# A change to a kernel

A Trainium2 kernel in Tile. Each change is traced through the code before it is run; then its result is given, and at the end why.

## The inputs

From the reference program:

~~~python
D_MODEL = 1024
BATCH = 1
SEQ = 256
DEPTH = 2
HEAD_DIM = 64
BLOCK = 128
A_GROUPS = ((128, 1), (512, 4), (2048, 16))
A_HEADS = 12
A_W = A_HEADS * HEAD_DIM
B_Q_HEADS = 16
B_KV_HEADS = 2
B_WINDOW = 128
B_QW = B_Q_HEADS * HEAD_DIM
B_KVW = B_KV_HEADS * HEAD_DIM
C_HEADS = 8
C_KEY_DIM = 64
C_VAL_DIM = 128
C_CHUNK = 128
C_QK = C_HEADS * C_KEY_DIM
C_V = C_HEADS * C_VAL_DIM
N_BRANCH = 3
D_FF = 2816
ROPE_THETA = 10000.0
LN_EPS = 1e-5
ALPHA = (2.0 * DEPTH) ** 0.25
BETA = (8.0 * DEPTH) ** -0.25
IN_SPLITS = (A_W, A_W, A_W, A_W, A_W, A_W, A_W, A_W, A_W, B_QW, B_KVW, B_KVW, C_QK, C_QK, C_V, C_V, N_BRANCH * D_MODEL)
V_COLS = (2, 5, 8, 11, 14)
IN_COLS = sum(IN_SPLITS)
kernel_name = 'hybrid_dilated_swa_retention_macaron_deepnorm'
_drawn_inputs = setup_inputs
def setup_inputs(seed: int = 0) -> dict:
    key = jax.random.key(seed)
    ks = jax.random.split(key, 20)
    f32 = jnp.float32
    def nrm(k, shape, scale):
        return jax.random.normal(k, shape, f32) * scale
    x = jax.random.normal(ks[0], (BATCH, SEQ, D_MODEL), f32)
    offsets = jax.random.randint(ks[1], (BATCH, 1), 0, 4096, dtype=jnp.int32)
    positions = (jnp.arange(SEQ, dtype=jnp.int32)[None, :] + offsets).astype(jnp.int32)
    col_scale = jnp.concatenate([jnp.full((n,), BETA if i in V_COLS else 1.0, f32) for i, n in enumerate(IN_SPLITS)])
    w_in = nrm(ks[2], (DEPTH, D_MODEL, IN_COLS), D_MODEL ** -0.5) * col_scale
    gate_bias = nrm(ks[3], (DEPTH, N_BRANCH * D_MODEL), 0.02)
    attn_sinks = nrm(ks[4], (DEPTH, B_Q_HEADS), 0.5)
    w_proj_a = nrm(ks[5], (DEPTH, A_W, D_MODEL), BETA * A_W ** -0.5)
    w_proj_b = nrm(ks[6], (DEPTH, B_QW, D_MODEL), BETA * B_QW ** -0.5)
    w_proj_c = nrm(ks[7], (DEPTH, C_V, D_MODEL), BETA * C_V ** -0.5)
    w_out = nrm(ks[8], (DEPTH, D_MODEL, D_MODEL), BETA * D_MODEL ** -0.5)
    ffn1_up = nrm(ks[9], (DEPTH, D_MODEL, 2 * D_FF), D_MODEL ** -0.5)
    ffn1_down = nrm(ks[10], (DEPTH, D_FF, D_MODEL), BETA * D_FF ** -0.5)
    ffn2_up = nrm(ks[11], (DEPTH, D_MODEL, 2 * D_FF), D_MODEL ** -0.5)
    ffn2_down = nrm(ks[12], (DEPTH, D_FF, D_MODEL), BETA * D_FF ** -0.5)
    ln1_g = 1.0 + nrm(ks[13], (DEPTH, D_MODEL), 0.02)
    ln1_b = nrm(ks[14], (DEPTH, D_MODEL), 0.02)
    ln2_g = 1.0 + nrm(ks[15], (DEPTH, D_MODEL), 0.02)
    ln2_b = nrm(ks[16], (DEPTH, D_MODEL), 0.02)
    ln3_g = 1.0 + nrm(ks[17], (DEPTH, D_MODEL), 0.02)
    ln3_b = nrm(ks[18], (DEPTH, D_MODEL), 0.02)
    return {'x': x, 'positions': positions, 'w_in': w_in, 'gate_bias': gate_bias, 'attn_sinks': attn_sinks,
            'w_proj_a': w_proj_a, 'w_proj_b': w_proj_b, 'w_proj_c': w_proj_c, 'w_out': w_out,
            'ffn1_up': ffn1_up, 'ffn1_down': ffn1_down, 'ffn2_up': ffn2_up, 'ffn2_down': ffn2_down,
            'ln1_g': ln1_g, 'ln1_b': ln1_b, 'ln2_g': ln2_g, 'ln2_b': ln2_b, 'ln3_g': ln3_g, 'ln3_b': ln3_b}
def setup_inputs(seed=0):
    import zlib
    import numpy as np
    out = dict(_drawn_inputs(seed))
    spreads = {}
    factors = {'gate_bias': 64.0, 'attn_sinks': 25.19, 'w_proj_a': 4.295, 'w_proj_b': 4.003}
    for name, (base, spread) in spreads.items():
        noise = np.random.default_rng([zlib.crc32(name.encode()), seed]).standard_normal(out[name].shape)
        drawn = base * np.exp(spread * noise) if base else spread * noise
        out[name] = __import__('jax').numpy.asarray(drawn.astype(out[name].dtype))
    for name, factor in factors.items():
        out[name] = (out[name] * factor).astype(out[name].dtype)
    return out
~~~

## The kernel

This version passes the check below.

~~~python
import math
from collections import deque
from contextlib import ExitStack
import numpy as np
import concourse.bass as bass
import concourse.tile as tile
from concourse import mybir
F32 = mybir.dt.float32
F32R = mybir.dt.float32r
BF16 = mybir.dt.bfloat16
I32 = mybir.dt.int32
AF = mybir.ActivationFunctionType
OP = mybir.AluOpType
PS = bass.MemoryType.PSUM
S, D, DEPTH, DFF = 256, 1024, 2, 2816
NA, HB, HC = 12, 16, 8
ALPHA = float(np.float32((2.0 * DEPTH) ** 0.25))
EPS = float(np.float32(1e-5))
NEG = -1e30
AW = 768
OFF_QB = 9 * AW
OFF_KB = OFF_QB + 1024
OFF_CQ = OFF_KB + 256
OFF_CK = OFF_CQ + 512
OFF_CV = OFF_CK + 512
OFF_CG = OFF_CV + 1024
OFF_G = OFF_CG + 1024
NEAR_ORDER = np.concatenate([np.arange(r, 128, 4) for r in range(4)])
HEAD_ORDER = np.array([16 * (n // 32) + n % 16 + 32 * (n % 32 // 16) for n in range(64)])
SWAP = [i ^ 16 for i in range(32)]
def up_cols(j):
    return np.concatenate([np.arange(256 * j, 256 * j + 256), DFF + np.arange(256 * j, 256 * j + 256)])
def a_cols(part, s):
    return part * AW + 256 * s + np.arange(256)
def roped(cols):
    return cols.reshape(-1, 64)[:, HEAD_ORDER].reshape(-1)
def mixer_chunks():
    out = []
    for n in range(2):
        out.append(("cv", n, OFF_CV + 512 * n + np.arange(512)))
    out.append(("cq", 0, roped(OFF_CQ + np.arange(512))))
    out.append(("ck", 0, roped(OFF_CK + np.arange(512))))
    for n in range(2):
        out.append(("bq", n, roped(OFF_QB + 512 * n + np.arange(512))))
    out.append(("bkv", 0, np.concatenate([roped(OFF_KB + np.arange(128)), OFF_KB + 128 + np.arange(128), a_cols(2, 0)])))
    for n in range(2):
        out.append(("cg", n, OFF_CG + 512 * n + np.arange(512)))
    aqk = lambda s, g: out.append(("aqk", (s, g), np.concatenate([roped(a_cols(3 * g, s)), roped(a_cols(3 * g + 1, s))])))
    for s in range(3):
        for g in range(3):
            aqk(s, g)
        if s == 1:
            out.append(("av0", 0, np.concatenate([a_cols(2, 1), a_cols(2, 2)])))
        out.append(("avf", s, np.concatenate([a_cols(5, s), a_cols(8, s)])))
    return out
def k_groups(kt):
    r = kt % 4
    return ([(0, r)] if r else []) + [(k, 4) for k in range(r, kt, 4)]
def plan():
    out = []
    std = lambda n: 512 * n + np.arange(512)
    def ffn(w):
        for j in range(11):
            out.append((w + "_up", "up", j, up_cols(j), 8))
        for n in range(2):
            out.append((w + "_down", "down", n, std(n), 22))
    ffn("ffn1")
    for kind, arg, cols in mixer_chunks():
        out.append(("w_in", kind, arg, cols, 8))
    gate = lambda b, n: out.append(("w_in", "gate", (b, n), OFF_G + 1024 * b + std(n), 8))
    proj = lambda b, n, w, kt: out.append((w, "proj", (b, n), std(n), kt))
    for n in range(2):
        gate(1, n)
    for n in range(2):
        proj(1, n, "w_proj_b", 8)
    for b, w, kt in ((2, "w_proj_c", 8), (0, "w_proj_a", 6)):
        for n in range(2):
            gate(b, n)
            proj(b, n, w, kt)
    for n in range(2):
        out.append(("w_out", "out", n, std(n), 8))
    ffn("ffn2")
    return out
def unit_order():
    p = plan()
    units = [(c, k, n) for c, (_, _, _, _, kt) in enumerate(p) for k, n in k_groups(kt)]
    return p, units
def masks():
    i = np.arange(256)
    near = 128 + NEAR_ORDER[:, None] - i
    far = np.arange(128)[:, None] % 64 - i[:64]
    d = i[128:, None] - i
    ok = [(near >= 0) & (near <= 128), far >= 0, (far >= 0) & (far % 4 == 0), (d >= 0) & (d <= 127)]
    return np.ascontiguousarray(np.where(np.concatenate(ok, axis=1), 0.0, NEG).astype(np.float32))
def decay():
    f = np.float32
    h = np.arange(HC, dtype=f)
    lg = np.log1p(-np.exp2(f(-5.0) - h))
    i = np.arange(256, dtype=f)
    rel = i[None, :] - np.arange(128, dtype=f)[:, None]
    t = np.exp(lg[:, None, None] * np.maximum(rel, f(0.0)))
    t = np.where(rel >= 0, t, f(0.0)) * f(0.125)
    return np.ascontiguousarray(t.transpose(1, 0, 2)).astype(f)
class Kernel:
    PREP = 3
    STAGE = 3
    SLABS = 8
    def __init__(self, ctx, tc, a):
        self.tc, self.nc, self.a = tc, tc.nc, a
        self.ctx = ctx
        pool = lambda n, **k: ctx.enter_context(tc.tile_pool(name=n, **k))
        self.per = pool("per", bufs=1)
        self.wst = pool("wst", bufs=self.STAGE)
        self.whl = pool("whl", bufs=4)
        self.sml = pool("sml", bufs=4)
        self.acc = pool("acc", bufs=3, space=PS)
        self.pt = pool("pt", bufs=1, space=PS)
        self.p1 = pool("p1", bufs=1, space=PS)
        self.tasks, self.fresh = [[], []], []
        self.pairs = []
        self.room = {"pair": 0, "quad": 0}
        self.waiting = deque()
        self.now = 0
    def start(self, gen):
        self.fresh.append(gen)
    def queue(self, gen, kind):
        self.waiting.append((self.now + 2, gen, kind))
    def step(self, gens):
        alive = []
        for g in gens:
            try:
                next(g)
                alive.append(g)
            except StopIteration:
                pass
        return alive
    def tick(self, half):
        self.pairs = self.step(self.pairs)
        alive = self.step(self.tasks[half])
        kind = self.waiting and self.waiting[0][0] <= self.now and self.waiting[0][2]
        if kind and (half == 1 if kind == "two" else self.now >= self.room[kind]):
            g = self.waiting.popleft()[1]
            next(g)
            (alive if kind == "two" else self.pairs).append(g)
            if kind != "two":
                self.room = {k: self.now + (8 if kind == "pair" else 14) for k in self.room}
        self.tasks[half] = alive + self.fresh
        self.fresh = []
        self.now += 1
    def busy(self):
        return self.waiting or self.fresh or self.pairs or self.tasks[0] or self.tasks[1]
    def drain(self):
        while self.busy():
            self.tick(0)
            self.tick(1)
    def build_units(self):
        self.chunks, self.units = [], []
        off = 0
        for l in range(DEPTH):
            p, us = unit_order()
            base = len(self.chunks)
            for c, (w, kind, arg, cols, kt) in enumerate(p):
                self.chunks.append(dict(layer=l, gemm=w, kind=kind, arg=arg, kt=kt, left=[0, 0], ps=[None, None],
                                        idx=c))
            for c, k, n in us:
                self.units.append((base + c, k, n, off))
                off += 128 * n * 512
        for c, k, n, _ in self.units:
            self.chunks[c]["left"][0] += 1
            self.chunks[c]["left"][1] += 1
        self.dma_next = 0
        self.hi_next = self.lo_next = 0
        self.staged, self.ready = {}, {}
    def dma_until(self, u):
        while self.dma_next <= min(u, len(self.units) - 1):
            _, _, n, off = self.units[self.dma_next]
            t = self.wst.tile([128, 4, 512], F32, name="ws")
            w = self.a["w"]
            src = bass.AP(tensor=w.tensor, offset=w.offset + off, ap=[[n * 512, 128], [1, n * 512]])
            self.nc.sync.dma_start(t[:, :n].rearrange("p k n -> p (k n)"), src)
            self.staged[self.dma_next] = t
            self.dma_next += 1
    def dma_early(self, v, k):
        _, _, n, off = self.units[v]
        if k == 0:
            self.staged[v] = self.wst.tile([128, 4, 512], F32, name="ws")
            self.ready[v] = tuple(self.whl.tile([128, 4, 512], F32R, name=x) for x in ("wh", "wl"))
            self.dma_next = self.hi_next = self.lo_next = v + 1
        w = self.a["w"]
        self.nc.sync.dma_start(self.staged[v][:, k], bass.AP(tensor=w.tensor, offset=w.offset + off + 512 * k,
                                                             ap=[[n * 512, 128], [1, 512]]))
    def split_early(self, v, ks):
        for k in ks:
            self.split(*(x[:, k] for x in self.ready[v]), self.staged[v][:, k])
        if k == 3:
            self.dma_until(v + self.STAGE)
    def hi_until(self, u):
        while self.hi_next <= min(u, len(self.units) - 1):
            v = self.hi_next
            n = self.units[v][2]
            self.dma_until(v)
            wh = self.whl.tile([128, 4, 512], F32R, name="wh")
            wl = self.whl.tile([128, 4, 512], F32R, name="wl")
            self.ready[v] = (wh, wl)
            self.nc.scalar.activation(wh[:, :n], self.staged[v][:, :n], AF.Copy)
            self.hi_next += 1
    def lo_until(self, u):
        self.hi_until(u)
        while self.lo_next <= min(u, len(self.units) - 1):
            v = self.lo_next
            n = self.units[v][2]
            ws = self.staged.pop(v)
            wh, wl = self.ready[v]
            self.nc.vector.tensor_tensor(wl[:, :n], ws[:, :n], wh[:, :n].bitcast(F32), op=OP.subtract)
            self.lo_next += 1
            self.dma_until(v + self.STAGE)
    def mm_unit(self, u, t, mid=None, tick=False):
        nc = self.nc
        c, k0, n, _ = self.units[u]
        ch = self.chunks[c]
        if ch["ps"][t] is None:
            ch["ps"][t] = self.acc.tile([128, 512], F32, name="acc")
        ps = ch["ps"][t]
        wh, wl = self.ready[u]
        if k0 == 0 and t == 0:
            if ch["kind"] == "avf" and ch["arg"] == 2:
                assert self.b_done == 4
                self.queue_yT(1, 8)
            elif ch["kind"] == "proj" and ch["arg"] == (1, 1):
                self.queue_yT(2, 8)
            elif ch["kind"] == "gate" and ch["arg"] == (0, 0):
                self.drain()
                self.queue_yT(0, 6)
        ch["left"][t] -= 1
        parts = self.parts(ch, t)
        for i, (c0, c1, f) in enumerate(parts):
            for k in range(n):
                if mid and k == n // 2:
                    mid()
                pairs = f(k0 + k, wh[:, k], wl[:, k])
                for j, (a, b) in enumerate(pairs):
                    first = k0 + k == 0 and i == 0 and j == 0
                    last = ch["left"][t] == 0 and k == n - 1 and j == 2
                    nc.tensor.matmul(ps[:, c0:c1], a, b, start=first, stop=last, skip_group_check=len(parts) > 1)
        if tick:
            self.tick(t)
        if ch["left"][t] == 0:
            getattr(self, "done_" + ch["kind"])(ch, t, ps)
            ch["ps"][t] = None
    def parts(self, ch, t):
        kind = ch["kind"]
        def pairs(k):
            if kind == "down":
                return self.hT[0][:, k], self.hT[1][:, k]
            if kind in ("proj", "out"):
                hi, lo = (self.mT if kind == "out" else self.yT[ch["arg"][0]])[k // 4]
                return hi[:, k % 4], lo[:, k % 4]
            return self.xT[0][:, k], self.xT[1][:, k]
        def tokens(i, order, c0=0, c1=512):
            def f(k, wh, wl):
                h, l = (order(v, i) for v in pairs(k))
                return (l, wh[:, c0:c1]), (h, wl[:, c0:c1]), (h, wh[:, c0:c1])
            return f
        def channels(b):
            def f(k, wh, wl):
                h, l = pairs(k)
                c = slice(128 * b, 128 * b + 128)
                return (wl[:, c], h), (wh[:, c], l), (wh[:, c], h)
            return f
        nat = lambda v, i: v[:, 128 * i:128 * i + 128]
        if kind in ("cq", "ck", "bq", "aqk", "gate", "proj") or kind == "up" and ch["arg"] > 1 or kind == "bkv" and t == 0:
            return [(256 * b, 256 * b + 256, channels(2 * t + b)) for b in range(2)]
        if kind == "bkv":
            return [(256 * i, 256 * i + 256, tokens(i, nat, 256)) for i in range(2)]
        return [(0, 512, tokens(t, nat))]
    def setup(self):
        nc, a = self.nc, self.a
        self.x = [self.per.tile([128, 1024], F32, name=f"x{t}") for t in range(2)]
        self.ident = self.per.tile([128, 128], F32, name="ident")
        load = lambda t, n: nc.sync.dma_start(self.x[t][:, 512 * n:512 * n + 512],
                                              a["x"][128 * t:128 * t + 128, 512 * n:512 * n + 512])
        nc.scalar.dma_start(self.ident, a["ident"])
        load(0, 0)
        self.dma_early(0, 0)
        load(0, 1)
        for k in range(1, 4):
            self.dma_early(0, k)
        load(1, 0)
        load(1, 1)
        for v in (1, 2):
            for k in range(4):
                self.dma_early(v, k)
        self.dma_until(self.STAGE - 1)
        self.xT = [self.per.tile([128, 8, 256], F32R, name=f"xT{i}") for i in range(2)]
        self.mask = self.per.tile([128, 640], F32, name="mask")
        self.sink = self.per.tile([128, DEPTH, HB], F32, name="sink")
        self.nhalf = self.per.tile([128, 8], F32, name="nhalf")
        nc.vector.memset(self.nhalf, -0.5)
        self.cos = self.per.tile([128, 256], F32, name="cos")
        self.sin = self.per.tile([128, 256], F32, name="sin")
        self.gbias = self.per.tile([128, DEPTH, 3, 8], F32, name="gbias")
        self.st = [self.per.tile([128, 2, 6], F32, name=f"st{t}") for t in range(2)]
    def warm_up(self, n):
        if n == 6:
            self.zero = self.fp.tile([128, 512], BF16, name="zero")
            self.nc.vector.memset(self.zero, 0.0)
            self.warm = self.p1.tile([128, 512], F32, name="S", bufs=2)
        for _ in range(n):
            self.nc.tensor.matmul(self.warm, self.zero[:, :128], self.zero, start=True, stop=True)
    def late_setup(self):
        nc, a, p = self.nc, self.a, self.fp
        sk, ps = a["attn_sinks"], a["pos"]
        pos = p.tile([128, 256], I32, name="pos")
        freq = p.tile([128, 2], F32, name="freq")
        for _ in range(4):
            yield
        q = nc.sync
        q.dma_start(pos, bass.AP(tensor=ps.tensor, offset=ps.offset, ap=[[0, 128], [1, 256]]))
        q.dma_start(freq, a["freq"])
        q.dma_start(self.gbias.rearrange("p l b n -> p (l b n)"), a["gate_bias"])
        q.dma_start(self.sink, bass.AP(tensor=sk.tensor, offset=sk.offset, ap=[[0, 128], [HB, DEPTH], [1, HB]]))
        q.dma_start(self.mask, a["mask"])
        for _ in range(6):
            yield
        ang = p.tile([128, 256], F32, name="ang")
        n = p.tile([128, 256], F32, name="n")
        nc.vector.tensor_copy(n, pos)
        nc.vector.tensor_scalar(ang, n, freq[:, 0:1], None, op0=OP.mult)
        yield
        nc.vector.tensor_scalar(n, ang, float(1.0 / (2.0 * math.pi)), None, op0=OP.mult)
        nc.vector.tensor_scalar(n, n, 12582912.0, None, op0=OP.add)
        nc.vector.tensor_scalar(n, n, 12582912.0, None, op0=OP.subtract)
        yield
        rest = 2.0 * math.pi
        for bits in (7, 7, 7, 24):
            u = 2.0 ** (math.floor(math.log2(rest)) - bits + 1)
            part = round(rest / u) * u if bits == 24 else math.floor(rest / u) * u
            rest -= part
            nc.vector.scalar_tensor_tensor(ang, n, -float(part), ang, op0=OP.mult, op1=OP.add)
        yield
        lim = 3.1415925
        nc.vector.tensor_scalar(ang, ang, lim, -lim, op0=OP.min, op1=OP.max)
        nc.scalar.activation(self.sin, ang, AF.Sin, scale=freq[:, 1:2])
        nc.vector.tensor_scalar(n, ang, -1.0, None, op0=OP.mult)
        nc.vector.tensor_tensor(ang, ang, n, op=OP.max)
        yield
        nc.vector.tensor_scalar(ang, ang, -1.0, math.pi / 2.0, op0=OP.mult, op1=OP.add)
        nc.scalar.activation(self.cos, ang, AF.Sin)
        yield
    def load_gain(self, queue, which, l, tiles):
        self.g, self.b = tiles
        for t, n in ((self.g, "g"), (self.b, "b")):
            v = self.a[f"ln{which}_{n}"]
            queue.dma_start(t, bass.AP(tensor=v.tensor, offset=v.offset + l * D, ap=[[0, 128], [1, D]]))
    def split(self, hi, lo, ps):
        self.nc.scalar.activation(hi, ps, AF.Copy)
        self.nc.vector.tensor_tensor(lo, ps, hi.bitcast(F32), op=OP.subtract)
    def x_transposes(self, t, js=(0, 1)):
        nc = self.nc
        for j in js:
            pool, tag, n = ((self.pt, "T", 1), (self.p1, "S", 2))[j]
            ps = pool.tile([128, 4, 128], F32, name=tag, bufs=n)
            for k in range(4):
                c = 512 * j + 128 * k
                nc.tensor.transpose(ps[:, k], self.x[t][:, c:c + 128], self.ident)
            sl = lambda v: v[:, 4 * j:4 * j + 4, 128 * t:128 * t + 128]
            self.split(sl(self.xT[0]), sl(self.xT[1]), ps)
    def residual(self, t, n, ps, scale):
        nc = self.nc
        xs = self.x[t][:, 512 * n:512 * n + 512]
        nc.vector.scalar_tensor_tensor(xs, xs, scale, ps, op0=OP.mult, op1=OP.add)
        nc.vector.bn_stats(self.st[t][:, n], xs)
    def norm(self, t, eps):
        nc = self.nc
        mv = self.sml.tile([128, 2], F32, name="mv")
        nc.vector.bn_aggr(mv, self.st[t])
        rs = self.sml.tile([128, 1], F32, name="rs")
        nc.vector.tensor_scalar(rs, mv[:, 1:2], eps, None, op0=OP.add)
        nc.gpsimd.tensor_tensor(rs, rs, self.nhalf[:, 0:1], op=OP.pow)
        for n in range(2):
            sl = slice(512 * n, 512 * n + 512)
            xs = self.x[t][:, sl]
            nc.vector.scalar_tensor_tensor(xs, xs, mv[:, 0:1], self.g[:, sl], op0=OP.subtract, op1=OP.mult)
            nc.vector.scalar_tensor_tensor(xs, xs, rs, self.b[:, sl], op0=OP.mult, op1=OP.add)
    def done_up(self, ch, t, ps):
        nc, j = self.nc, ch["arg"]
        if j > 1:
            if t == 0:
                self.sa = self.fp.tile([128, 512], F32, name="sa", bufs=2)
                nc.scalar.activation(self.sa, ps, AF.Silu)
                return
            h = self.fp.tile([128, 2, 256], F32, name="h", bufs=2)
            nc.vector.tensor_tensor(h, self.sa, ps, op=OP.mult)
            self.split(self.hT[0][:, 2 * j:2 * j + 2], self.hT[1][:, 2 * j:2 * j + 2], h)
            return
        sa = self.fp.tile([128, 512], F32, name="sa", bufs=2)[:, :256]
        nc.scalar.activation(sa, ps[:, :256], AF.Silu)
        if t == 0:
            self.h = self.fp.tile([128, 2, 256], F32, name="h", bufs=2)
        nc.vector.tensor_tensor(self.h[:, t], sa, ps[:, 256:], op=OP.mult)
        if t == 1:
            self.start(self.h_transposes(j, self.h))
    def h_transposes(self, j, h):
        nc = self.nc
        ps = self.pt.tile([128, 2, 256], F32, name="T")
        for b in range(2):
            for t in range(2):
                nc.tensor.transpose(ps[:, b, 128 * t:128 * t + 128], h[:, t, 128 * b:128 * b + 128], self.ident)
        self.split(self.hT[0][:, 2 * j:2 * j + 2], self.hT[1][:, 2 * j:2 * j + 2], ps)
        yield
    def done_down(self, ch, t, ps):
        n = ch["arg"]
        self.residual(t, n, ps, 2.0 * ALPHA)
        if n == 1:
            self.norm(t, 4.0 * EPS)
    def rope(self, dst, ps):
        nc = self.nc
        n = ps.shape[1]
        t1, t2 = (self.mp.tile([128, 2, 256], F32, name="rt", bufs=3)[:, :n] for _ in range(2))
        trig = lambda v: v[:, None, :].to_broadcast([128, n, 256])
        nc.vector.stream_shuffle(t2, ps, SWAP)
        nc.vector.tensor_tensor(t1, ps, trig(self.cos), op=OP.mult)
        nc.vector.tensor_tensor(t2, t2, trig(self.sin), op=OP.mult)
        dst(t1, t2)
    def roped(self, half, ps, slab, order="nat"):
        dst = slab[:, 2 * half:2 * half + 2]
        ps = ps.rearrange("p (b t) -> p b t", b=2)
        def add(t1, t2):
            if order == "nat":
                self.nc.vector.tensor_tensor(dst, t1, t2, op=OP.add)
                return
            for b in range(2):
                if order == "quad":
                    v = lambda x: x[:, b].rearrange("p (a c) -> p c a", c=4)
                    d = dst[:, b].rearrange("p (c a) -> p c a", c=4)
                else:
                    v = lambda x: x[:, b].rearrange("p (t a c) -> p t c a", t=2, c=4)
                    d = dst[:, b].rearrange("p (t c a) -> p t c a", t=2, c=4)
                self.nc.vector.tensor_tensor(d, v(t1), v(t2), op=OP.add)
        self.rope(add, ps)
    def new_slab(self):
        return self.mp.tile([128, 4, 256], F32, name="slab", bufs=self.SLABS)
    def new_y(self, form="p (t c) -> p t c", n=2):
        d = dict(zip("bt" if n == 8 else "tc", (n, 2048 // n)))
        return self.mp.tile([128, 2048], F32, name="y", bufs=3).rearrange(form, **d)
    def done_aqk(self, ch, t, ps):
        s, g = ch["arg"]
        if t == 0:
            self.aqk[s, g] = self.new_slab()
        self.roped(t, ps, self.aqk[s, g], "quad" if g else "nat" if t else "near")
    def done_av0(self, ch, t, ps):
        if t == 0:
            self.vn = self.mp.tile([128, 2, 2, 256], F32, name="vn")
        self.nc.scalar.activation(self.vn[:, :, t], ps.rearrange("p (s c) -> p s c", s=2), AF.Copy)
    def done_avf(self, ch, t, ps):
        nc, s = self.nc, ch["arg"]
        if t == 0:
            self.vf[s] = self.mp.tile([128, 4, 256], F32, name="va", bufs=2)
            self.stage = self.new_slab().rearrange("p (t g) c -> p t g c", t=2)
        nc.scalar.activation(self.stage[:, t], ps.rearrange("p (g c) -> p g c", g=2), AF.Copy)
        self.start(self.restack(self.vf[s], self.stage, t))
        if t == 1:
            self.queue(self.a_quad(s), "quad")
    def restack(self, vf, stage, t):
        for r in range(4):
            for g in range(2):
                p0 = 64 * g + 32 * t
                self.nc.sync.dma_start(vf[p0:p0 + 32, r], stage[r::4, t, g])
        yield
    def done_bkv(self, ch, t, ps):
        nc = self.nc
        if t == 1:
            self.y[0] = self.new_y("p (b t) -> p b t", 8)
            nc.scalar.activation(self.y[0][:, 6:8], ps.rearrange("p (t c) -> p t c", t=2), AF.Copy)
            return
        self.kb = self.mp.tile([128, 2, 256], F32, name="kb")
        self.vb = self.mp.tile([128, 2, 128], F32, name="vb")
        def add(t1, t2):
            for n in range(2):
                r = slice(64 * n, 64 * n + 64)
                for e in range(2):
                    nc.vector.tensor_tensor(self.kb[64 * e:64 * e + 64, n], t1[r, 0], t2[r, 0], op=OP.add)
        self.rope(add, ps[:, None, :256])
        vT = self.mp.tile([128, 512], F32, name="rt", bufs=3)
        nc.scalar.activation(vT[:, :256], ps[:, 256:], AF.Copy)
        self.start(self.vb_task(vT))
    def vb_task(self, vT):
        nc = self.nc
        ps = self.pt.tile([128, 2, 128], F32, name="T")
        for t in range(2):
            nc.tensor.transpose(ps[:, t], vT[:, 128 * t:128 * t + 128], self.ident)
        nc.scalar.activation(self.vb, ps, AF.Copy)
        yield
    def probs(self):
        return self.mp.tile([128, 768], F32, name="an", bufs=2).rearrange("p (e k) -> p e k", e=2)
    def far_probs(self):
        return self.mp.tile([128, 1024], F32, name="af")
    def bank(self, name):
        pool, bufs = (self.pt, 1) if name == "T" else (self.p1, 2 if name == "S" else 1)
        return pool.tile([128, 512], F32, name=name, bufs=bufs)
    def transposes(self, groups, bank):
        nc = self.nc
        ps = self.bank(bank)
        copies, c = [], 0
        for P, lo, hi in groups:
            n = 128 * (hi - lo)
            for i in range(lo, hi):
                nc.tensor.transpose(ps[:, c + 128 * (i - lo):c + 128 * (i - lo) + 128], P[:, 128 * i:128 * i + 128], self.ident)
            copies.append((P[:, 128 * lo:128 * hi], ps[:, c:c + n]))
            c += n
        return lambda: [nc.scalar.activation(d, x, AF.Copy) for d, x in copies]
    def pair_scores(self, q, k, banks="SS"):
        Sp = [self.bank(x) for x in banks]
        for t in range(2):
            for e in range(2):
                r = slice(64 * e, 64 * e + 64)
                self.nc.tensor.matmul(Sp[e][:, 128 * t:128 + 256 * t], q[r, 128 * t:128 * t + 128],
                                      k[r, :128 * t + 128], start=True, stop=True)
        return Sp
    def masked(self, P, Sp, mask, mx):
        self.nc.vector.tensor_tensor_reduce(out=P, in0=Sp, in1=mask, op0=OP.add, op1=OP.max, scale=1.0, scalar=-3e38,
                                            accum_out=mx)
    def exp(self, P, nm, den):
        self.nc.scalar.activation(P, P, AF.Exp, bias=nm, scale=0.125, accum_out=den)
    TILES = (slice(0, 128), slice(128, 384))
    def near_max(self, Sp, b, stat):
        P = self.probs()
        mx = self.sml.tile([128, 2, 2], F32, name="mx")
        for e in range(2):
            for t in range(2):
                self.masked(P[:, e, self.TILES[t]], Sp[e][:, self.TILES[t]], self.mask[:, 128 - 128 * t:256], mx[:, t, e:e + 1])
        self.nc.vector.tensor_scalar(stat[:, 0, :, 2 * b:2 * b + 2], mx, -0.125, None, op0=OP.mult)
        return P
    def near_exp(self, P, b, stat):
        for e in range(2):
            h = 2 * b + e
            for t in range(2):
                self.exp(P[:, e, self.TILES[t]], stat[:, 0, t, h:h + 1], stat[:, 1, t, h:h + 1])
    def far_scores(self, s, Sp):
        for b in range(2):
            for rp in range(2):
                for g in range(2):
                    k = self.aqk[s, g + 1]
                    c0 = 256 * b + 128 * rp + 64 * g
                    for e in range(2):
                        for c in range(2):
                            r = slice(64 * e, 64 * e + 64)
                            tq = slice(64 * (2 * rp + c), 64 * (2 * rp + c) + 64)
                            self.nc.tensor.matmul(Sp[e][64 * c:64 * c + 64, c0:c0 + 64], k[r, b, tq], k[r, 2 + b, tq],
                                                  start=True, stop=True)
        return Sp
    FAR = [(h, rp, slice(256 * h + 128 * rp, 256 * h + 128 * rp + 128)) for h in range(4) for rp in range(2)]
    def far_max(self, Sp, stat):
        F = self.far_probs()
        mx = self.sml.tile([128, 2, 4], F32, name="fx")
        for h, rp, sl in self.FAR:
            c0 = 256 * (h // 2) + 128 * rp
            self.masked(F[:, sl], Sp[h % 2][:, c0:c0 + 128], self.mask[:, 256:384], mx[:, rp, h:h + 1])
        self.nc.vector.tensor_scalar(stat[:, 0], mx, -0.125, None, op0=OP.mult)
        return F
    def a_quad(self, s):
        nc = self.nc
        new = lambda n: self.sml.tile([128, 2, 2, 4], F32, name=n, bufs=2)
        near, far, moved, f, w = (new(n) for n in ("near", "far", "moved", "af", "aw"))
        places = [(slice(32 * r, 32 * r + 32), t, slice(64 * (r % 2) + 32 * t, 64 * (r % 2) + 32 * t + 32), r // 2)
                  for r in range(4) for t in range(2)]
        k = self.aqk[s, 0]
        def move(i):
            for rows, t, to, rp in places:
                nc.gpsimd.tensor_copy(moved[to, i, rp], near[rows, i, t])
        Sp = self.pair_scores(k[:, 0], k[:, 2])
        yield
        P = [self.near_max(Sp, 0, near)]
        yield
        self.near_exp(P[0], 0, near)
        Sp = self.pair_scores(k[:, 1], k[:, 3])
        Sf = self.far_scores(s, [self.pt.tile([128, 512], F32, name="T"), self.p1.tile([128, 512], F32, name="U")])
        yield
        P.append(self.near_max(Sp, 1, near))
        move(0)
        yield
        F = self.far_max(Sf, far)
        self.near_exp(P[1], 1, near)
        move(1)
        yield
        top = self.sml.tile([128, 2, 4], F32, name="top", bufs=2)
        nc.vector.tensor_tensor(top, moved[:, 0], far[:, 0], op=OP.min)
        for g, x in enumerate((moved, far)):
            nc.vector.tensor_tensor(f[:, g], top, x[:, 0], op=OP.subtract)
        for h, rp, sl in self.FAR:
            self.exp(F[:, sl], far[:, 0, rp, h:h + 1], far[:, 1, rp, h:h + 1])
        yield
        nc.scalar.activation(f, f, AF.Exp)
        yield
        for g, x in enumerate((moved, far)):
            nc.vector.tensor_tensor(w[:, g], f[:, g], x[:, 1], op=OP.mult)
        nc.vector.tensor_tensor(top, w[:, 0], w[:, 1], op=OP.add)
        nc.vector.reciprocal(top, top)
        for g in range(2):
            nc.vector.tensor_tensor(f[:, g], f[:, g], top, op=OP.mult)
        yield
        fn = self.sml.tile([128, 2, 4], F32, name="fn", bufs=2)
        for rows, t, to, rp in places:
            nc.scalar.activation(fn[rows, t], f[to, 0, rp], AF.Copy)
        for b in range(2):
            for e in range(2):
                for t in range(2):
                    sl = P[b][:, e, self.TILES[t]]
                    nc.scalar.activation(sl, sl, AF.Copy, scale=fn[:, t, 2 * b + e:2 * b + e + 1])
        yield
        for h, rp, sl in self.FAR:
            nc.scalar.activation(F[:, sl], F[:, sl], AF.Copy, scale=f[:, 1, rp, h:h + 1])
        yield
        x = [p.rearrange("p e k -> p (e k)") for p in P]
        a = self.transposes([(x[0], 0, 4)], "T"), self.transposes([(x[0], 4, 6), (x[1], 0, 2)], "S")
        yield
        for c in a:
            c()
        a = self.transposes([(x[1], 2, 6)], "S")
        yield
        a()
        a = self.transposes([(F, 0, 4)], "T"), self.transposes([(F, 4, 8)], "S")
        yield
        for c in a:
            c()
        yield
        U = self.a_values(s, P, F)
        yield
        nc.scalar.activation(self.y[0][:, 2 * s:2 * s + 2].rearrange("p b (a r) -> p b r a", r=4),
                             U.rearrange("p b (r a) -> p b r a", r=4), AF.Copy)
    def a_values(self, s, P, F):
        nc = self.nc
        U = self.p1.tile([128, 2, 256], F32, name="U")
        near = self.y[0][:, 6:8] if s == 0 else self.vn[:, s - 1]
        mm = lambda out, v, p, first, last: nc.tensor.matmul(out, v, p, start=first, stop=last, skip_group_check=True)
        for b in range(2):
            head = lambda e: (U[64 * e:64 * e + 64, b], slice(64 * (2 * b + e), 64 * (2 * b + e) + 64), P[b][:, e],
                              F[:, 256 * (2 * b + e):256 * (2 * b + e) + 256])
            for e in range(2):
                u, v, p, _ = head(e)
                mm(u.rearrange("p (r t a) -> p t r a", r=4, t=2), near[:, 0, v], p[:, 0:256], True, False)
            for e in range(2):
                u, v, p, _ = head(e)
                mm(u.rearrange("p (r t a) -> p t r a", r=4, t=2)[:, 1], near[:, 1, v], p[:, 256:384], False, False)
            for r in range(4):
                for e in range(2):
                    u, v, _, p = head(e)
                    mm(u[:, 64 * r:64 * r + 64], self.vf[s][:, r, v], p[:, 64 * r:64 * r + 64], False, r == 3)
        return U
    def done_bq(self, ch, t, ps):
        n = ch["arg"]
        if t == 0:
            self.bq[n] = self.new_slab()
            if n == 0:
                self.y[1] = self.new_y("p (b t) -> p b t", 8)
        self.roped(t, ps, self.bq[n])
    def b_quad(self, n, q):
        nc, l = self.nc, self.layer
        h = 8 * n + 4 * q
        Sp = [self.pair_scores(self.bq[n][:, 2 * q + b], self.kb[:, n], x) for b, x in enumerate(("SS", "TX"))]
        P = [self.probs() for _ in range(2)]
        mx, nm, den, es = ([self.sml.tile([128, 2, 2], F32, name=x) for _ in range(2)] for x in ("bmx", "bnm", "bden", "bes"))
        sk = lambda b, e: self.sink[:, l, h + 2 * b + e:h + 2 * b + e + 1]
        def top(b):
            for e in range(2):
                for t in range(2):
                    self.masked(P[b][:, e, self.TILES[t]], Sp[b][e][:, self.TILES[t]], self.mask[:, 512 - 128 * t:640],
                                mx[b][:, e, t:t + 1])
                nc.vector.tensor_scalar(mx[b][:, e], mx[b][:, e], 0.125, sk(b, e), op0=OP.mult, op1=OP.max)
            nc.vector.tensor_scalar(nm[b], mx[b], -1.0, None, op0=OP.mult)
        def exps(b):
            for e in range(2):
                for t in range(2):
                    self.exp(P[b][:, e, self.TILES[t]], nm[b][:, e, t:t + 1], den[b][:, e, t:t + 1])
                nc.scalar.activation(es[b][:, e], mx[b][:, e], AF.Exp, bias=sk(b, e), scale=-1.0)
        def total(b):
            nc.vector.tensor_tensor(den[b], den[b], es[b], op=OP.add)
            nc.vector.reciprocal(den[b], den[b])
        def scale(b):
            for e in range(2):
                for t in range(2):
                    sl = P[b][:, e, self.TILES[t]]
                    nc.scalar.activation(sl, sl, AF.Copy, scale=den[b][:, e, t:t + 1])
        yield
        stages = (top, exps, total, scale)
        for i in range(len(stages) + 1):
            for b in (1, 0):
                if 0 <= i - b < len(stages):
                    stages[i - b](b)
            yield
        x = [p.rearrange("p e k -> p (e k)") for p in P]
        a = [self.transposes(g, k) for g, k in (([(x[0], 0, 4)], "S"), ([(x[0], 4, 6), (x[1], 0, 2)], "S"), ([(x[1], 2, 6)], "T"))]
        yield
        for c in a:
            c()
        yield
        U = self.p1.tile([128, 2, 256], F32, name="U")
        v = self.vb[:, :, 64 * n:64 * n + 64]
        for i in range(2):
            for j in range(2):
                for e in range(2):
                    u = U[64 * e:64 * e + 64, i]
                    nc.tensor.matmul(u[:, 128 * j:], v[:, j], P[i][:, e, 256 * j:256 + 128 * j], start=j == 0, stop=j == 1,
                                     skip_group_check=True)
        yield
        nc.scalar.activation(self.y[1][:, 4 * n + 2 * q:4 * n + 2 * q + 2], U, AF.Copy)
        self.b_done += 1
    def done_cq(self, ch, t, ps):
        if t == 0:
            self.cqk = [self.new_slab(), None]
        self.roped(t, ps, self.cqk[0])
    def done_ck(self, ch, t, ps):
        if t == 0:
            self.cqk[1] = self.new_slab()
        self.roped(t, ps, self.cqk[1])
        if t == 1:
            self.queue(self.c_heads(), "two")
            self.dec = []
            for i in range(2):
                d = self.new_slab()
                self.nc.gpsimd.dma_start(d, self.a["decay"][:, 4 * i:4 * i + 4])
                self.dec.append(d)
    def done_cg(self, ch, t, ps):
        nc, n = self.nc, ch["arg"]
        assert self.c_done >= 4 * n + 4
        z = self.mp.tile([128, 512], F32, name="rt", bufs=3)
        nc.scalar.activation(z, ps, AF.Silu)
        y = self.y[2][:, t, 512 * n:512 * n + 512]
        nc.vector.tensor_tensor(y, y, z, op=OP.mult)
        if n == 1 and t == 1:
            for i in range(2):
                for q in range(2):
                    self.queue(self.b_quad(i, q), "pair")
    def done_cv(self, ch, t, ps):
        n = ch["arg"]
        if n == 0 and t == 0:
            self.y[2] = self.new_y()
        if t == 0:
            self.cv[n] = self.mp.tile([128, 4, 256], F32, name="va", bufs=2).rearrange("p (t a) c -> p t (a c)", t=2)
        self.nc.scalar.activation(self.cv[n][:, t], ps, AF.Copy)
    def c_heads(self):
        self.c_scores(0)
        yield
        yield
        self.c_values(0)
        yield
        self.c_stats(0)
        self.c_scores(1)
        yield
        self.c_norm(0)
        yield
        self.c_values(1)
        yield
        self.c_stats(1)
        yield
        self.c_norm(1)
        yield
    def c_scores(self, n):
        nc = self.nc
        heads = []
        for b, banks in enumerate(("SS", "TX")):
            Sp = [self.bank(x) for x in banks]
            Q, K = ([x[64 * e:64 * e + 64, 2 * n + b] for e in range(2)] for x in self.cqk)
            for e in range(2):
                nc.tensor.matmul(Sp[e][:, 0:256], K[e][:, 0:128], Q[e], start=True, stop=True)
            for e in range(2):
                nc.tensor.matmul(Sp[e][:, 256:384], K[e][:, 128:256], Q[e][:, 128:256], start=True, stop=True)
            A = self.probs()
            heads += [(A[:, e], Sp[e]) for e in range(2)]
        for h, (A, Sp) in enumerate(heads):
            dec = self.dec[n][:, h]
            nc.vector.tensor_tensor(A[:, 0:256], Sp[:, 0:256], dec, op=OP.mult)
            nc.vector.tensor_tensor(A[:, 256:384], Sp[:, 256:384], dec[:, 0:128], op=OP.mult)
        self.c_a = [A for A, _ in heads]
        self.c_r = self.y[2].rearrange("p t (h d) -> p t h d", d=128)[:, :, 4 * n:4 * n + 4]
    def c_values(self, n):
        nc = self.nc
        for b in range(2):
            U = self.bank("UX"[b]).rearrange("p (t e d) -> p t e d", t=2, e=2)
            for e in range(2):
                A = self.c_a[2 * b + e]
                v = self.cv[n][:, :, 128 * (2 * b + e):128 * (2 * b + e) + 128]
                nc.tensor.matmul(U[:, 0, e], A[:, 0:128], v[:, 0], start=True, stop=True)
                nc.tensor.matmul(U[:, 1, e], A[:, 128:256], v[:, 0], start=True, stop=False)
                nc.tensor.matmul(U[:, 1, e], A[:, 256:384], v[:, 1], start=False, stop=True)
            nc.scalar.activation(self.c_r[:, :, 2 * b:2 * b + 2], U, AF.Copy)
    def c_stats(self, n):
        nc, r = self.nc, self.c_r
        st = self.sml.tile([128, 8, 6], F32, name="cst", bufs=1)
        self.c_mv = self.sml.tile([128, 8, 2], F32, name="cmv", bufs=2)
        for i in range(8):
            nc.vector.bn_stats(st[:, i], r[:, i // 4, i % 4])
            nc.vector.bn_aggr(self.c_mv[:, i], st[:, i:i + 1])
        self.c_rs = self.sml.tile([128, 8], F32, name="crs", bufs=2)
        nc.vector.tensor_scalar(self.c_rs, self.c_mv[:, :, 1], EPS, None, op0=OP.add)
        nc.gpsimd.tensor_tensor(self.c_rs, self.c_rs, self.nhalf, op=OP.pow)
        self.c_out = r
    def c_norm(self, n):
        for i in range(8):
            r = self.c_out[:, i // 4, i % 4]
            self.nc.vector.tensor_scalar(r, r, self.c_mv[:, i, 0:1], self.c_rs[:, i:i + 1], op0=OP.subtract, op1=OP.mult)
        self.c_done = 4 * n + 4
    def pair(self):
        return tuple(self.mp.tile([128, 4, 256], F32R, name="slab", bufs=self.SLABS) for _ in range(2))
    def queue_yT(self, br, nb):
        self.yT[br] = {}
        for half in range(2):
            self.tasks[half].append(self.yT_task(br, range(2 * half, nb, 4)))
    def yT_task(self, br, blocks):
        nc = self.nc
        if br == 2:
            yield
        for b in blocks:
            if b // 4 not in self.yT[br]:
                self.yT[br][b // 4] = self.pair()
            if br == 2:
                ps = self.pt.tile([128, 2, 256], F32, name="T")
                for i in range(2):
                    for t in range(2):
                        nc.tensor.transpose(ps[:, i, 128 * t:128 * t + 128],
                                            self.y[br][:, t, 128 * (b + i):128 * (b + i) + 128], self.ident)
            else:
                ps = self.y[br][:, b:b + 2]
            hi, lo = self.yT[br][b // 4]
            self.split(hi[:, b % 4:b % 4 + 2], lo[:, b % 4:b % 4 + 2], ps)
            yield
    def done_gate(self, ch, t, ps):
        nc, (br, n) = self.nc, ch["arg"]
        if br == 1:
            if n == 0 and t == 0:
                self.m = self.mp.tile([128, 2048], F32, name="y", bufs=3).rearrange("p (n c) -> p n c", n=4)
            g = self.m[:, 2 * n + t]
        else:
            g = self.gate[n, t] = self.mp.tile([128, 512], F32, name="rt", bufs=3)
        for i in range(2):
            sl = slice(256 * i, 256 * i + 256)
            b = 4 * n + 2 * t + i
            nc.scalar.activation(g[:, sl], ps[:, sl], AF.Sigmoid, bias=self.gbias[:, ch["layer"], br, b:b + 1])
    def done_proj(self, ch, t, ps):
        nc, (br, n) = self.nc, ch["arg"]
        m = self.m[:, 2 * n + t]
        if br == 1:
            nc.vector.tensor_tensor(m, ps, m, op=OP.mult)
            return
        g = self.gate[n, t]
        nc.vector.tensor_tensor(g, ps, g, op=OP.mult)
        nc.vector.tensor_tensor(m, m, g, op=OP.add)
        if br == 0:
            if t == 0:
                self.mT.append(self.pair())
            hi, lo = self.mT[n]
            self.split(hi[:, 2 * t:2 * t + 2], lo[:, 2 * t:2 * t + 2], m.rearrange("p (b t) -> p b t", b=2))
            if n == 1 and t == 1:
                self.load_gain(self.nc.gpsimd, 2, ch["layer"], [self.mp.tile([128, 1024], F32, name="slab", bufs=self.SLABS)
                                                for _ in range(2)])
    def done_out(self, ch, t, ps):
        n = ch["arg"]
        self.residual(t, n, ps, ALPHA)
        if n == 1:
            self.norm(t, EPS)
    def open_phase(self, kind, l):
        es = ExitStack()
        if kind == "ffn":
            self.fp = es.enter_context(self.tc.tile_pool(name="ffn", bufs=1, reuse_waits="tile"))
            self.hT = [self.fp.tile([128, 22, 256], F32R, name=f"hT{i}") for i in range(2)]
        else:
            self.mp = es.enter_context(self.tc.tile_pool(name="mix", bufs=1, reuse_waits="tile"))
            self.layer = l
            self.aqk, self.vf, self.y, self.bq = {}, {}, {}, {}
            self.b_p, self.cv, self.yT, self.gate = {}, {}, {}, {}
            self.b_done = 0
            self.mT = []
        return es
    def run(self):
        self.build_units()
        self.setup()
        W = 3
        which = {"ffn1": 1, "mix": 2, "ffn2": 3}
        phases = []
        for u, (c, _, _, _) in enumerate(self.units):
            ph = (self.chunks[c]["layer"], self.phase_name(c))
            if not phases or phases[-1][0] != ph:
                phases.append([ph, u, u])
            phases[-1][2] = u + 1
        for i, ((l, name), s, e) in enumerate(phases):
            es = self.open_phase("mix" if name == "mix" else "ffn", l)
            if i == 0:
                first = s + 1
                self.warm_up(6)
                for j in range(2):
                    self.x_transposes(0, (j,))
                    if j == 0:
                        self.warm_up(3)
                    self.split_early(0, (2 * j, 2 * j + 1))
                self.mm_unit(0, 0, lambda: (self.x_transposes(1), self.split_early(1, range(4))))
                self.mm_unit(0, 1)
                self.split_early(2, range(4))
                self.lo_until(W)
                self.start(self.late_setup())
            else:
                first = s + W
                for u in (s, s + 1):
                    self.mm_unit(u, 0)
                self.mm_unit(s + 2, 0, lambda: (self.x_transposes(1), self.hi_until(s + W)))
                self.lo_until(s + W)
                for j in range(W):
                    self.mm_unit(s + j, 1, tick=True)
                    self.lo_until(s + W + j)
                    self.hi_until(s + W + j + 1)
            for u in range(first, e - W):
                if u == s + 8 and name != "mix":
                    self.load_gain(self.nc.sync, which[name], l, [self.fp.tile([128, 1024], F32, name=f"gain{j}") for j in range(2)])
                self.mm_unit(u, 0, tick=True)
                self.hi_until(u + 3)
                self.mm_unit(u, 1, tick=True)
                self.lo_until(u + 3)
            self.drain()
            for u in range(e - W, e):
                self.mm_unit(u, 0)
                if u == e - 2:
                    self.lo_until(e)
            for j in range(W):
                if j == W - 1:
                    self.lo_until(e + 1)
                    if i + 1 < len(phases):
                        self.x_transposes(0)
                    self.lo_until(e + 2)
                self.mm_unit(e - W + j, 1)
            es.close()
        for t in range(2):
            for n in range(2):
                sl = slice(512 * n, 512 * n + 512)
                self.nc.sync.dma_start(self.a["out"][0, 128 * t:128 * t + 128, sl], self.x[t][:, sl])
    def phase_name(self, c):
        g = self.chunks[c]["gemm"]
        return g[:4] if g.startswith("ffn") else "mix"
def build(tc, a):
    with ExitStack() as ctx:
        k = Kernel(ctx, tc, a)
        ctx.enter_context(tc.manual_schedule())
        k.run()
def host_arrays(inputs):
    f = np.float32
    get = lambda n: np.asarray(inputs[n])
    w = []
    for l in range(DEPTH):
        p, us = unit_order()
        mats = {g: get({"ffn1_up": "ffn1_up", "ffn1_down": "ffn1_down"}.get(g, g))[l] for g in {c[0] for c in p}}
        for c, k, n in us:
            g, _, _, cols, _ = p[c]
            u = mats[g][128 * k:128 * (k + n)][:, cols]
            w.append(np.ascontiguousarray(u.reshape(n, 128, 512).transpose(1, 0, 2)).reshape(-1))
    pos = get("positions").astype(np.int32).reshape(S)
    arrays = {
        "x": np.ascontiguousarray(get("x").reshape(S, D)),
        "w": np.concatenate(w),
        "pos": np.ascontiguousarray(pos),
        "freq": freq(),
        "gate_bias": np.ascontiguousarray(get("gate_bias").reshape(DEPTH * 24, 128).T),
        "mask": masks(),
        "decay": decay(),
        "ident": np.eye(128, dtype=f),
    }
    for n in ("attn_sinks", "ln1_g", "ln1_b", "ln2_g", "ln2_b", "ln3_g", "ln3_b"):
        arrays[n] = np.ascontiguousarray(get(n))
    return arrays
def freq():
    inv = np.power(np.float32(10000.0), -np.arange(32, dtype=np.float32) / np.float32(32)).astype(np.float32)
    c = HEAD_ORDER[np.arange(128) % 64]
    return np.ascontiguousarray(np.stack([inv[c % 32], np.where(c < 32, -1.0, 1.0)], axis=1).astype(np.float32))
def kernel(**inputs):
    import concourse.bacc as _bacc
    from concourse.bass_utils import run_bass_kernel_spmd as _run
    nc = _bacc.Bacc("TRN2", target_bir_lowering=False, num_devices=1)
    arrays, aps = {}, {}
    for name, v in host_arrays(inputs).items():
        arrays[f"in_{name}_dram"] = v
        aps[name] = nc.dram_tensor(f"in_{name}_dram", v.shape, mybir.dt.from_np(v.dtype), kind="ExternalInput").ap()
    aps["out"] = nc.dram_tensor("out_0_dram", (1, S, D), F32, kind="ExternalOutput").ap()
    with tile.TileContext(nc) as tc:
        build(tc, aps)
    r = _run(nc, [arrays], core_ids=[0])
    return r.results[0]["out_0_dram"]
~~~

## The check

Each version is built for the chip and then run in the instruction-level simulator with its race detector on. The run must end, and the outputs must be finite and agree with the reference within bounds. A version can fail by a data race, a semaphore race, a deadlock, NaN or inf, wrong values, a read of memory that it has not written, or a refusal by the build. The simulator fills memory that was never written with NaN and refuses most reads of bytes that still belong to an earlier tile. Tile gives a tile its slot at its first write; tiles of one tag take their slots in the order in which the code first writes them, while other ready work may be reordered; a deadlock over slots is found when the kernel is built.

## Change 1, to the kernel above

~~~diff
--- before.py
+++ after.py
@@ -143,7 +143,7 @@
             next(g)
             (alive if kind == "two" else self.pairs).append(g)
             if kind != "two":
-                self.room = {k: self.now + (8 if kind == "pair" else 14) for k in self.room}
+                self.room = {k: self.now + (8 if kind == "pair" else 12) for k in self.room}
         self.tasks[half] = alive + self.fresh
         self.fresh = []
         self.now += 1
@@ -574,7 +574,7 @@
         yield
         self.near_exp(P[0], 0, near)
         Sp = self.pair_scores(k[:, 1], k[:, 3])
-        Sf = self.far_scores(s, [self.pt.tile([128, 512], F32, name="T"), self.p1.tile([128, 512], F32, name="U")])
+        Sf = self.far_scores(s, [self.bank(x) for x in "TX"])
         yield
         P.append(self.near_max(Sp, 1, near))
         move(0)
@@ -612,14 +612,8 @@
             nc.scalar.activation(F[:, sl], F[:, sl], AF.Copy, scale=f[:, 1, rp, h:h + 1])
         yield
         x = [p.rearrange("p e k -> p (e k)") for p in P]
-        a = self.transposes([(x[0], 0, 4)], "T"), self.transposes([(x[0], 4, 6), (x[1], 0, 2)], "S")
-        yield
-        for c in a:
-            c()
-        a = self.transposes([(x[1], 2, 6)], "S")
-        yield
-        a()
-        a = self.transposes([(F, 0, 4)], "T"), self.transposes([(F, 4, 8)], "S")
+        a = [self.transposes(g, k) for g, k in (([(x[0], 0, 4)], "T"), ([(x[0], 4, 6), (x[1], 0, 2)], "S"), ([(x[1], 2, 6)], "S"),
+                                                ([(F, 0, 4)], "X"), ([(F, 4, 8)], "U"))]
         yield
         for c in a:
             c()
~~~

### Trace

1. Hunks in order.
   - `tick`: `room` after a quad goes from +14 to +12. This moves later launches from `waiting`.
   - `a_quad` scores: the far score banks go from T and U to T and X.
   - `a_quad` transposes: three rounds (T,S / S / T,S) become one round on T, S, S, X, U. All copies come one step later, and two yields disappear.

2. PSUM space. `acc` has 3 banks, T 1, S 2, U 1 and X 1, which is 8 banks of 2 KiB. X already exists through `c_scores`, `c_values` and `b_quad`. `bank("X")` and `bank("U")` give `p1` tiles with bufs=1 under those same tags, so no bank is added.

3. Operands of the new round. `(x[0], 0, 4)` fills columns 0-511 of T. The mixed group fills 256+256 columns of the first S, and `(x[1], 2, 6)` fills 512 columns of the second S. `(F, 0, 4)` and `(F, 4, 8)` fill X and U. Every P block (6+6) and F block (8) is written once, and each bank holds 512 fp32. The copies go back in place from PSUM by ScalarE. Every transpose input was scaled in step 8 or 9 of the generator, so each source is written first.

4. Does U collide inside one quad? Transposes write U in generator step 10, and copies read it in step 11. `a_values` then takes a new U in step 12, after the copy is issued on ScalarE. The earlier copy needs only earlier TensorE work, so this closes.

5. Quad step numbers, one per tick from launch L: 0 `pair_scores` (S,S); 1 `near_max`; 2 scores on S,S and far on T,X; 3 `near_max`; 4 `far_max` reads T,X; 5 to 9 exps and scaling; 10 transposes; 11 copies; 12 `a_values`; 13 copy of U. The old count ran to 15.

6. Quad against next quad at +12. At L+12 the old one issues `a_values` on U, and the new one writes S,S, whose copies went out at L+11. At L+14 the new one writes T,X, both free, and old U was copied at L+13. A pair before a quad (+8): `b_quad` writes S,S,T in step 6 and copies them in step 7, then writes U in step 8 and copies it in step 9. The quad's first writes are S,S at +8. No overlap in either case.

7. Who else uses T during quads? `vb_task` runs at `bkv`, long before. `c_heads` ends before `b_quad` is queued, by the assert in `done_cg`. `yT_task` with `br == 2` takes T: it transposes and calls `split` within one step. Can such a step fall between a quad's T write and T read? That needs tick numbers.

8. Ticks in the mixer phase. Every mixer chunk has two units (kt 8 gives (0,4),(4,4); kt 6 gives (0,2),(2,4)). From unit 3 on, unit u ticks at 2u (half 0) and 2u+1 (half 1), up to a constant. Chunk c finishes t=1 with `now` = 4c+4. Chunks: cv 0-1, cq 2, ck 3, bq 4-5, bkv 6, cg 7-8, aqk 9-11, avf0 12, aqk 13-15, av0 16, avf1 17, aqk 18-20, avf2 21, gate(1,·) 22-23, proj(1,0) 24, proj(1,1) 25.

9. Launches. `done_cg` queues four pairs at now=36, ready at 38. They launch at 38, 46, 54 and 62, leaving room at 70. Quad 0 (queued at 52) launches at 70. Quad 1 (ready at 74) launched at 84 before and launches at 82 now. Quad 2 is queued at 88, ready at 90; it launched at 98 before, and now at max(90, 94) = 94. The `b_done == 4` assert is met at tick 84, since the last pair ends at 71.

10. `queue_yT(2, 8)` fires at the start of unit 50, t=0, with now=100. Half 0 holds blocks 0 and 4: tick 100 is the bare `if br == 2: yield`, tick 102 does block 0, tick 104 block 4. Half 1 holds blocks 2 and 6: 101 bare, 103, 105. So T is used at 102, 103, 104 and 105, each time with its `split` in the same step.

11. Old quad 2, L=98: T written at 100 and read by `far_max` at 102. `tick` runs `self.step(self.pairs)` before the half's tasks, so the read precedes the 102 use. Its next T write was at 108. This agrees with the passing code.

12. New quad 2, L=94: far T is written at 96 and read at 98, which is clear. Step 10 is tick 104: pairs run first, and quad 2 transposes into T. Then, in the same tick, half 0 runs block 4: `self.pt.tile([128, 2, 256], F32, name="T")`, four transposes, and `split`. Quad 2's copy out of T is only issued at tick 105.

13. Follow the order. T has one slot, so block 4's TensorE transposes wait until the quad's T tile is released, which needs the ScalarE copy of tick 105. In ScalarE's stream, block 4's `split` activation (tick 104) stands ahead of that copy. The PSUM page of the Trainium skill says the ScalarE queue is strict FIFO. That activation waits for block 4's transposes. The cycle is: transposes, copy, earlier activation, transposes. `tc.manual_schedule()` is entered, and the printed lines show nothing that would move the copy ahead.

14. Remaining tags at 104-107: `yT_task` does not touch S, X or U, and no pair or quad is left in `waiting`. `acc` is separate. Its `slab` demand is unchanged in order except for timing. The drain at `gate` (0,0) comes at unit 60, too late to matter.

15. Weighing: space, operands and quad-to-quad spacing close. The shorter room and removed yields put the transpose round of the third quad on the same tick as a `yT_task` step on the single T slot. The order is fixed by Python, so this happens on every build, in layer 0 already. The forecast is a slot deadlock found when the kernel is built.

Verdict before the run: it deadlocks (chance of passing: 5 in 100).

### Result

The version deadlocked.

~~~text
DeadlockException: Deadlock detected!
Tile T_5710 (needed by I-5711, InstMatmult from kernel.py::814) is waiting for a slot of tag 'T' (without tag= or offset=, a tile's tag is its name) of pool 'pt' (bufs=1); all of that tag's slots are held by T_5683.
Tile ws_5759 (needed by I-5760, InstDMACopy from kernel.py::180) is waiting for a slot of tag 'ws' (without tag= or offset=, a tile's tag is its name) of pool 'wst' (bufs=3); all of that tag's slots are held by ws_5496, ws_5559, ws_5656.
If the tiles on a line above must be live at the same time, raise bufs= for their tag or give some of them another tag.
  line 974, in kernel: with tile.TileContext(nc) as tc:
~~~

## Trying a fix

Step 13 found it: T_5683 fits the quad's T and T_5710 block 4's, with five banks of four transposes and `pair()`'s two tiles numbered between; the `ws` line follows. A repair must move block 4 off tick 104; dropping the bare yield keeps the change whole.

~~~diff
--- before.py
+++ after.py
@@ -803,6 +803,4 @@
     def yT_task(self, br, blocks):
         nc = self.nc
-        if br == 2:
-            yield
         for b in blocks:
             if b // 4 not in self.yT[br]:
~~~

Without the bare yield the four blocks use T at ticks 100 to 103, after `far_max` reads it at 98 and before the quad's transposes at 104. The new risk is slabs two ticks earlier: four for `yT[1]` and four for `yT[2]` make exactly eight, but the third quad's scores finish issuing at 96 and the staging slab's copies earlier. A count that tight leaves some doubt. Chance of passing: 90 in 100.

The patched version passed the check.

The run confirms that the patched order builds and that the outputs agree with the reference; it was not run on a chip. The patch cures the fault for the check, gives up no hunk of change 1, and only starts the `br == 2` blocks one step of their half earlier. Block 6 at 103 and the quad at 104 leave no idle tick between uses of `T`. The hunks of change 1 were not tested apart. A repair did not have to move block 4: by the tick count, a `room` of 14 would also part the two uses of `T`, at the cost of that hunk; that order was not run.

## Why change 1 failed

The deciding rule is that, in an in-order engine queue, the last reader of a one-slot tile must not stand behind an instruction that waits, directly or through other engines, for the tag's next tile. The single slot comes from the code and the message, and ScalarE's order from `tc.manual_schedule()`, which step 13 names.

Before the change the third quad launched at 98, so its transposes came at 108, after the blocks at 102 to 105.

On a chip. The build stops while the instructions are being ordered, so no program exists and nothing reaches a chip.

The trace in hindsight. Steps 9, 10, 12 and 13 decided it, and their numbers recount correctly. Step 15 is false in part: "The shorter room and removed yields put the transpose round" on that tick. The `room` change alone does so, since the round that writes `T` starts at generator step 10 in both versions of `a_quad`; launched at 98 it falls on 108 in both. The removed yields come after it. The patched version bears out the conflict on `T`: moving the blocks off tick 104 was enough. The `layer 0` claim rests on the tick count; the message does not name a layer.

To carry over. When a launch spacing between generators that share a one-slot tag changes, recount the launch ticks and lay every interval of that tag from first write to last read against the other tasks' ticks, including tasks queued by a fixed unit rather than by the spacing.
